# A change to a kernel

A Trainium2 kernel in Tile. Each change is traced through the code before it is run; then its result is given, and at the end why.

## The inputs

From the reference program:

~~~python
D_MODEL = 1024
BATCH = 1
SEQ = 512
DEPTH = 1
D_MIX = D_MODEL
D_RNN = D_MIX // 2
RNN_BLOCKS = 8
RNN_BW = D_RNN // RNN_BLOCKS
CONV_W = 4
RG_C = 8.0
D_ATT = D_MIX - D_RNN
HEAD_DIM = 64
N_HEADS = D_ATT // HEAD_DIM
Q_BLOCK = 128
D_FF = 2816
N_IN = 2 * D_RNN + 3 * D_ATT
EPS = 1e-6
kernel_name = "hybrid_rglru_stickbreaking_macaron"
_drawn_inputs = setup_inputs
def setup_inputs(seed: int = 0) -> dict:
    key = jax.random.key(seed)
    ks = jax.random.split(key, 24)
    f32 = jnp.float32
    def nrm(k, shape, scale):
        return jax.random.normal(k, shape, f32) * scale
    def gain(k, n):
        return 1.0 + 0.02 * jax.random.normal(k, (DEPTH, n), f32)
    a_base = jax.random.uniform(ks[13], (DEPTH, D_RNN), f32, 0.9, 0.999)
    s = a_base ** (1.0 / RG_C)
    rg_lambda = jnp.log(s) - jnp.log1p(-s)
    return {
        "x": nrm(ks[0], (BATCH, SEQ, D_MODEL), 1.0),
        "ffn1_norm": gain(ks[1], D_MODEL),
        "ffn1_w_gate": nrm(ks[2], (DEPTH, D_MODEL, D_FF), D_MODEL ** -0.5),
        "ffn1_w_up": nrm(ks[3], (DEPTH, D_MODEL, D_FF), D_MODEL ** -0.5),
        "ffn1_w_down": nrm(ks[4], (DEPTH, D_FF, D_MODEL), D_FF ** -0.5),
        "mix_norm": gain(ks[5], D_MODEL),
        "w_in": nrm(ks[6], (DEPTH, D_MODEL, N_IN), D_MODEL ** -0.5),
        "conv_w": nrm(ks[7], (DEPTH, CONV_W, D_RNN), CONV_W ** -0.5),
        "conv_b": nrm(ks[8], (DEPTH, D_RNN), 0.01),
        "rg_w_a": nrm(ks[9], (DEPTH, RNN_BLOCKS, RNN_BW, RNN_BW), RNN_BW ** -0.5),
        "rg_b_a": nrm(ks[10], (DEPTH, D_RNN), 0.01),
        "rg_w_x": nrm(ks[11], (DEPTH, RNN_BLOCKS, RNN_BW, RNN_BW), RNN_BW ** -0.5),
        "rg_b_x": nrm(ks[12], (DEPTH, D_RNN), 0.01),
        "rg_lambda": rg_lambda,
        "q_norm": gain(ks[14], HEAD_DIM),
        "k_norm": gain(ks[15], HEAD_DIM),
        "rnn_out_norm": gain(ks[16], D_RNN),
        "attn_out_norm": gain(ks[17], D_ATT),
        "w_out": nrm(ks[18], (DEPTH, D_MIX, D_MODEL), D_MIX ** -0.5),
        "ffn2_norm": gain(ks[19], D_MODEL),
        "ffn2_w_gate": nrm(ks[20], (DEPTH, D_MODEL, D_FF), D_MODEL ** -0.5),
        "ffn2_w_up": nrm(ks[21], (DEPTH, D_MODEL, D_FF), D_MODEL ** -0.5),
        "ffn2_w_down": nrm(ks[22], (DEPTH, D_FF, D_MODEL), D_FF ** -0.5),
    }
def setup_inputs(seed=0):
    import zlib
    import numpy as np
    out = dict(_drawn_inputs(seed))
    spreads = {}
    factors = {'ffn1_norm': 5.355,
     'mix_norm': 2.892,
     'rg_b_a': 64.0,
     'rg_b_x': 64.0,
     'q_norm': 8.0,
     'k_norm': 8.0,
     'rnn_out_norm': 133.124,
     'attn_out_norm': 137.052,
     'ffn2_norm': 30.559,
     'conv_b': 6.765}
    for name, (base, spread) in spreads.items():
        noise = np.random.default_rng([zlib.crc32(name.encode()), seed]).standard_normal(out[name].shape)
        drawn = base * np.exp(spread * noise) if base else spread * noise
        out[name] = __import__('jax').numpy.asarray(drawn.astype(out[name].dtype))
    for name, factor in factors.items():
        out[name] = (out[name] * factor).astype(out[name].dtype)
    return out
~~~

## The kernel

This version passes the check below.

~~~python
from contextlib import ExitStack, nullcontext
import concourse.bass as bass
import concourse.tile as tile
from concourse import mybir
from concourse.masks import make_identity
from concourse._compat import with_exitstack
F32 = mybir.dt.float32
F32R = mybir.dt.float32r
BF16 = mybir.dt.bfloat16
AF = mybir.ActivationFunctionType
ALU = mybir.AluOpType
PSUM = bass.MemoryType.PSUM
P = 128
T = 512
D = 1024
KD = D // P
DFF = 2816
NF = DFF // P
DR = 512
NJ = DR // P
NB = T // P
HD = 64
NH = 8
EPS = 1e-6
RG_C = 8.0
CHUNKS = [8, 7, 7]
WARM = 9
WEIGH = (1, 4, 5, 7, 9, 10, 13, 15, 16, 19)
FILL = (4, 8, 12, 16)
REST = (18, 23, 23)
C_G1, C_GM, C_G2 = 0, 8, 16
C_CW, C_CB, C_BA, C_BX, C_LAM = 24, 40, 44, 48, 52
C_RN, C_AN, C_QN, C_KN = 56, 60, 64, 65
NVEC = 66
@with_exitstack
def hybrid_layer_kernel(
    ctx: ExitStack,
    tc: tile.TileContext,
    xT: bass.AP,
    vecs: bass.AP,
    wg1: bass.AP,
    wu1: bass.AP,
    wd1: bass.AP,
    w_rg: bass.AP,
    w_qkv: bass.AP,
    bd_a: bass.AP,
    bd_x: bass.AP,
    w_out: bass.AP,
    wg2: bass.AP,
    wu2: bass.AP,
    wd2: bass.AP,
    out: bass.AP,
):
    nc = tc.nc
    const = ctx.enter_context(tc.tile_pool(name="const", bufs=1))
    wpool = ctx.enter_context(tc.tile_pool(name="wpool", bufs=3))
    xpool = ctx.enter_context(tc.tile_pool(name="xpool", bufs=1))
    stat = ctx.enter_context(tc.tile_pool(name="stat", bufs=2))
    banks = {}
    def psum(name, **tags):
        if banks:
            banks.pop("stack").close()
        banks["stack"] = ExitStack()
        banks["pool"] = banks["stack"].enter_context(
            tc.tile_pool(name=f"ps_{name}", bufs=1, space=PSUM, reuse_waits="tile")
        )
        banks["tags"] = tags
    def f32(ap):
        return ap.bitcast(F32)
    def bank(name, tag="b"):
        return banks["pool"].tile([P, T], F32, tag=tag, name=name, bufs=banks["tags"][tag])
    mhalf = const.tile([P, 8], F32, tag="mhalf", name="mhalf")
    nc.vector.memset(mhalf, -0.5)
    warm = const.tile([P, 8], F32, tag="warm", name="warm")
    nc.scalar.activation(warm, mhalf, AF.Sigmoid)
    vec = const.tile([P, NVEC], F32, tag="vec", name="vec")
    nc.sync.dma_start(vec, vecs)
    zero = const.tile([P, 1], F32, tag="zero", name="zero")
    nc.vector.memset(zero, 0.0)
    ones = const.tile([P, P], F32, tag="ones", name="ones")
    nc.vector.memset(ones, 1.0)
    ident = const.tile([P, P], F32, tag="ident", name="ident")
    make_identity(nc, ident)
    fut = const.tile([P, P], F32, tag="fut", name="fut")
    nc.vector.memset(fut, 0.0)
    nc.gpsimd.affine_select(
        out=fut, in_=fut, pattern=[[-1, P]], compare_op=ALU.is_gt, fill=-1e30, base=0, channel_multiplier=1
    )
    ident_b = const.tile([P, P], BF16, tag="ident_b", name="ident_b")
    nc.vector.tensor_copy(ident_b, ident)
    fut_b = const.tile([P, P], BF16, tag="fut_b", name="fut_b")
    nc.vector.tensor_copy(fut_b, fut)
    x = [xpool.tile([P, T], F32, tag=f"x{k}", name=f"x{k}") for k in range(KD)]
    def weights(src, name, n=KD * P):
        raw = wpool.tile([P, n], F32, tag="wr", name=f"r_{name}")
        nc.sync.dma_start(raw, src)
        hi = wpool.tile([P, n], F32R, tag="wh", name=f"h_{name}")
        nc.scalar.copy(hi, raw)
        lo = wpool.tile([P, n], F32R, tag="wl", name=f"l_{name}")
        nc.vector.tensor_sub(lo, raw, f32(hi))
        return hi, lo
    def weights_early(*args):
        with tc.high_priority(offset=200):
            return weights(*args)
    def mm3(out_, wh, wl, ah, al, start, stop):
        nc.tensor.matmul(out_, wh, ah, start=start, stop=False)
        nc.tensor.matmul(out_, wh, al, start=False, stop=False)
        nc.tensor.matmul(out_, wl, ah, start=False, stop=stop)
    class Normed:
        def __init__(self, name):
            self.name = name
            self.h, self.l = [], []
            self.acc = None
        def add(self, xk, gain, j):
            n = self.name
            h = xpool.tile([P, T], F32R, tag="xh", name=f"xh_{n}{j}", bufs=8)
            nc.scalar.activation(h, xk, AF.Copy, scale=gain)
            l = xpool.tile([P, T], F32R, tag="xl", name=f"xl_{n}{j}", bufs=8)
            nc.vector.scalar_tensor_tensor(
                l, xk, gain, f32(h), op0=ALU.mult, op1=ALU.subtract
            )
            self.h.append(h)
            self.l.append(l)
        def square(self, xk, j):
            n = self.name
            if self.acc is None:
                self.acc = stat.tile([P, T], F32, tag="sqa", name=f"sqa_{n}", bufs=1)
                nc.scalar.activation(self.acc, xk, AF.Square)
            else:
                sq = stat.tile([P, T], F32, tag="sq", name=f"sq_{n}{j}")
                nc.scalar.activation(sq, xk, AF.Square)
                nc.gpsimd.tensor_add(self.acc, self.acc, sq)
        def rsqrt(self, dim):
            n = self.name
            pt = bank(f"pst_{n}", "y")
            for b in range(NB):
                self.summed = nc.tensor.matmul(
                    pt[:, b : b + 1],
                    self.acc[:, b * P : (b + 1) * P],
                    ones[:, 0:1],
                    start=True,
                    stop=True,
                )
            m = stat.tile([P, NB], F32, tag="m", name=f"m_{n}")
            nc.vector.tensor_scalar(
                m, pt[:, 0:NB], 1.0 / dim, EPS, op0=ALU.mult, op1=ALU.add
            )
            r = stat.tile([P, NB], F32, tag="r", name=f"r_{n}")
            nc.gpsimd.tensor_tensor(r, m, mhalf[:, 0:NB], op=ALU.pow)
            self.r = r
        def spread(self):
            n, r = self.name, self.r
            pt = bank(f"psr_{n}", "y")
            for b in range(NB):
                self.spreading = nc.tensor.transpose(
                    pt[:, b * P : (b + 1) * P], r[:, b : b + 1].to_broadcast([P, P]), ident
                )
            rb = stat.tile([P, T], F32, tag="rb", name=f"rb_{n}", bufs=1)
            nc.scalar.copy(rb, pt)
            self.rb = rb
    def ffn(name, xn, wg, wu, wd, first, done):
        with tc.tile_pool(name=f"ffn_{name}", bufs=2, reuse_waits="tile") as fp:
            def products(f, between=None):
                n = f"{name}{f}"
                gh, gl = weights(wg[f], f"g{n}")
                uh, ul = weights(wu[f], f"u{n}")
                pg, pu = bank(f"pg{n}"), bank(f"pu{n}")
                for pt, wh, wl in ((pg, gh, gl), (pu, uh, ul)):
                    for k in range(KD):
                        s = slice(k * P, (k + 1) * P)
                        mm3(pt, wh[:, s], wl[:, s], xn.h[k], xn.l[k], k == 0, k == KD - 1)
                    if between and pt is pg:
                        between()
                return pg, pu
            ahead = first() if first else [products(0)]
            xn.rsqrt(D)
            ahead.append(products(len(ahead), xn.spread))
            rb = xn.rb
            f0 = 0
            for c, nf in enumerate(CHUNKS):
                hh, hl = [], []
                for f in range(f0, f0 + nf):
                    n = f"{name}{f}"
                    pg, pu = ahead[f] if f < len(ahead) else products(f)
                    g = fp.tile([P, T], F32, tag="g", name=f"gg{n}")
                    nc.vector.tensor_mul(g, pg, rb)
                    sg = fp.tile([P, T], F32, tag="sg", name=f"sg{n}")
                    nc.scalar.activation(sg, g, AF.Sigmoid)
                    u = fp.tile([P, T], F32, tag="u", name=f"uu{n}")
                    nc.vector.tensor_mul(u, pu, rb)
                    nc.vector.tensor_mul(u, u, g)
                    h = fp.tile([P, T], F32, tag="h", name=f"hf{n}")
                    nc.vector.tensor_mul(h, u, sg)
                    h_h = fp.tile([P, T], F32R, tag="hh", name=f"hh{n}", bufs=9)
                    nc.scalar.copy(h_h, h)
                    h_l = fp.tile([P, T], F32R, tag="hl", name=f"hl{n}", bufs=9)
                    nc.vector.tensor_sub(h_l, h, f32(h_h))
                    hh.append(h_h)
                    hl.append(h_l)
                last = c == len(CHUNKS) - 1
                for k in range(KD):
                    n = f"{name}{c}_{k}"
                    wh, wl = weights(wd[k, :, f0 * P : (f0 + nf) * P], f"d{n}", nf * P)
                    cuts = (0, T // 2, T) if last and done is None and k == KD - 1 else (0, T)
                    for t0, t1 in zip(cuts, cuts[1:]):
                        t = slice(t0, t1)
                        pt = bank(f"pd{n}_{t0}")
                        for i in range(nf):
                            s = slice(i * P, (i + 1) * P)
                            mm3(pt[:, t], wh[:, s], wl[:, s], hh[i][:, t], hl[i][:, t], i == 0, i == nf - 1)
                        nc.vector.scalar_tensor_tensor(
                            x[k][:, t], pt[:, t], 0.5, x[k][:, t], op0=ALU.mult, op1=ALU.add
                        )
                        if last and done is None:
                            nc.sync.dma_start(out[:, k, t], x[k][:, t])
                    if last and done is not None:
                        done(k)
                f0 += nf
    psum("ffn_a", b=6, y=2)
    pt = bank("warm")
    for _ in range(WARM):
        nc.tensor.matmul(pt[:, :P], ones, ones, start=True, stop=True)
    n1 = Normed("a")
    def first_products():
        with tc.tile_pool(name="first", bufs=1, reuse_waits="tile") as fi:
            ws = [(wg1, 0), (wu1, 0), (wg1, 1), (wu1, 1)]
            raw, hi, lo, pts = [], [], [], []
            last = None
            for i in range(len(ws)):
                raw.append(fi.tile([P, KD * P], F32, tag=f"wr{i}", name=f"first_r{i}"))
                hi.append(fi.tile([P, KD * P], F32R, tag=f"wh{i}", name=f"first_h{i}"))
                lo.append(fi.tile([P, KD * P], F32R, tag=f"wl{i}", name=f"first_l{i}"))
                pts.append(bank(f"first_p{i}"))
            for kk in range(KD // 2):
                s = slice(2 * kk * P, (2 * kk + 2) * P)
                nc.sync.dma_start(x[2 * kk], xT[:, 2 * kk, :])
                for i, (w, f) in enumerate(ws):
                    nc.sync.dma_start(raw[i][:, s], w[f][:, s])
                nc.sync.dma_start(x[2 * kk + 1], xT[:, 2 * kk + 1, :])
            for kk in range(KD // 2):
                s = slice(2 * kk * P, (2 * kk + 2) * P)
                ks = (2 * kk, 2 * kk + 1)
                for k in ks:
                    n1.add(x[k], vec[:, C_G1 + k : C_G1 + k + 1], k)
                    if k == ks[0]:
                        nc.vector.tensor_copy(hi[0][:, s], raw[0][:, s])
                        for i in range(1, len(ws)):
                            copied = nc.scalar.copy(hi[i][:, s], raw[i][:, s])
                            last = copied if kk == 1 else last
                        for i in range(len(ws)):
                            nc.vector.tensor_sub(lo[i][:, s], raw[i][:, s], f32(hi[i][:, s]))
                for k in ks:
                    s = slice(k * P, (k + 1) * P)
                    for wp, xp in ((hi, n1.h), (hi, n1.l), (lo, n1.h)):
                        for i in range(len(ws)):
                            nc.tensor.matmul(
                                pts[i],
                                wp[i][:, s],
                                xp[k],
                                start=k == 0 and wp is hi and xp is n1.h,
                                stop=k == KD - 1 and wp is lo,
                            )
            with tc.issue_after(last.ins):
                for k in range(KD):
                    n1.square(x[k], k)
        return [(pts[0], pts[1]), (pts[2], pts[3])]
    nm = Normed("m")
    def into(norm, c):
        def done(k):
            norm.add(x[k], vec[:, c + k : c + k + 1], k)
            norm.square(x[k], k)
        return done
    ffn("a", n1, wg1, wu1, wd1, first_products, into(nm, C_GM))
    mix = ctx.enter_context(ExitStack())
    mp = mix.enter_context(tc.tile_pool(name="mix", bufs=2, reuse_waits="tile"))
    lam = vec[:, C_LAM : C_LAM + NJ]
    sm = [mp.tile([P, NJ], F32, tag=f"lam{i}", name=f"lam{i}", bufs=1) for i in range(5)]
    nc.scalar.activation(sm[0], lam, AF.Abs)
    nc.scalar.activation(sm[0], sm[0], AF.Sigmoid, scale=-1.0)
    nc.vector.tensor_scalar(sm[1], sm[0], -1.0, 2.0, op0=ALU.mult, op1=ALU.add)
    nc.vector.reciprocal(sm[1], sm[1])
    nc.vector.tensor_mul(sm[1], sm[1], sm[0])
    nc.vector.tensor_mul(sm[2], sm[1], sm[1])
    nc.vector.tensor_scalar(sm[3], sm[2], 1.0 / 17, 1.0 / 15, op0=ALU.mult, op1=ALU.add)
    for d in (13, 11, 9, 7, 5, 3, 1):
        nc.vector.tensor_mul(sm[3], sm[3], sm[2])
        nc.vector.tensor_scalar_add(sm[3], sm[3], 1.0 / d)
    nc.vector.tensor_mul(sm[3], sm[3], sm[1])
    nc.vector.tensor_scalar(sm[4], lam, -1.0, 0.0, op0=ALU.mult, op1=ALU.max)
    nc.vector.scalar_tensor_tensor(sm[4], sm[3], 2.0, sm[4], op0=ALU.mult, op1=ALU.add)
    half_c = mp.tile([P, NJ], F32, tag="half_c", name="half_c", bufs=1)
    nc.vector.tensor_scalar_mul(half_c, sm[4], RG_C / 2)
    neg_c = mp.tile([P, NJ], F32, tag="neg_c", name="neg_c", bufs=1)
    nc.vector.tensor_scalar_mul(neg_c, sm[4], -RG_C)
    gq = mp.tile([P, 1], F32, tag="gq", name="gq", bufs=1)
    nc.vector.tensor_scalar_mul(gq, vec[:, C_QN : C_QN + 1], HD**-0.5)
    gk = vec[:, C_KN : C_KN + 1]
    def blockdiag(src, name):
        raw = wpool.tile([P, NJ * P], F32, tag="wr", name=f"bd{name}")
        nc.sync.dma_start(raw, src)
        hi = rp.tile([P, NJ * P], F32R, tag=f"bdh{name}", name=f"bdh{name}", bufs=1)
        nc.scalar.copy(hi, raw)
        lo = rp.tile([P, NJ * P], F32R, tag=f"bdl{name}", name=f"bdl{name}", bufs=1)
        nc.vector.tensor_sub(lo, raw, f32(hi))
        return hi, lo
    def v1(c):
        return vec[:, c : c + 1]
    rnn = ExitStack()
    rp = rnn.enter_context(tc.tile_pool(name="rnn", bufs=1, reuse_waits="tile"))
    tau = rp.tile([P, NJ, T], F32, tag="tau", name="tau")
    dec = rp.tile([P, NJ, T], F32, tag="dec", name="dec")
    ix, gel, conv = [], [], []
    def project(j, between=None):
        pts = []
        for c, n in ((j, "xr"), (NJ + j, "ga")):
            wh, wl = weights_early(w_rg[c], f"{n}{j}")
            pt = bank(f"p{n}{j}")
            for k in range(KD):
                s = slice(k * P, (k + 1) * P)
                mm3(pt, wh[:, s], wl[:, s], nm.h[k], nm.l[k], k == 0, k == KD - 1)
            pts.append(pt)
            if between and n == "xr":
                between()
        return pts
    def convolve(j, pr, pg):
        xr = rp.tile([P, T + 3], F32, tag="xr", name=f"xr{j}")
        nc.vector.memset(xr[:, 0:3], 0.0)
        nc.vector.tensor_mul(xr[:, 3:], pr, nm.rb)
        g = rp.tile([P, T], F32, tag=f"gel{j}", name=f"gel{j}")
        nc.vector.tensor_mul(g, pg, nm.rb)
        xc = rp.tile([P, T], F32, tag="xc", name=f"xc{j}", bufs=2)
        nc.gpsimd.tensor_scalar(
            xc, xr[:, 3:], v1(C_CW + 3 * NJ + j), v1(C_CB + j), op0=ALU.mult, op1=ALU.add
        )
        for w in range(3):
            nc.vector.scalar_tensor_tensor(
                xc, xr[:, w : w + T], v1(C_CW + w * NJ + j), xc, op0=ALU.mult, op1=ALU.add
            )
        xch = rp.tile([P, T], F32R, tag="xch", name=f"xch{j}", bufs=2)
        nc.scalar.copy(xch, xc)
        xcl = rp.tile([P, T], F32R, tag="xcl", name=f"xcl{j}", bufs=2)
        nc.vector.tensor_sub(xcl, xc, f32(xch))
        conv.append((xc, xch, xcl))
        g2 = rp.tile([P, T], F32, tag="g2", name=f"g2{j}")
        nc.scalar.activation(g2, g, AF.Square)
        k0 = 2.0 * (2.0 / 3.141592653589793) ** 0.5
        nc.gpsimd.tensor_scalar(g2, g2, k0 * 0.044715, k0, op0=ALU.mult, op1=ALU.add)
        nc.gpsimd.tensor_mul(g2, g2, g)
        nc.scalar.activation(g2, g2, AF.Sigmoid)
        nc.gpsimd.tensor_mul(g, g, g2)
        gel.append(g)
    def gate(j):
        xc, xch, xcl = conv[j]
        s = slice(j * P, (j + 1) * P)
        pa = bank(f"pa{j}")
        mm3(pa, bah[:, s], bal[:, s], xch, xcl, True, True)
        px = bank(f"px{j}")
        mm3(px, bxh[:, s], bxl[:, s], xch, xcl, True, True)
        nc.scalar.activation(dec[:, j, :], pa, AF.Sigmoid, bias=v1(C_BA + j))
        nc.scalar.activation(tau[:, j, :], dec[:, j, :], AF.Tanh, scale=half_c[:, j : j + 1])
        i = rp.tile([P, T], F32, tag=f"ix{j}", name=f"ix{j}")
        box["gate"] = nc.scalar.activation(i, px, AF.Sigmoid, bias=v1(C_BX + j))
        nc.gpsimd.tensor_mul(i, i, xc)
        ix.append(i)
    yrh, yrl = [], []
    box = {}
    yn = Normed("r")
    def recur():
        with tc.issue_after(box["gate"].ins):
            for j in range(NJ):
                nc.scalar.activation(dec[:, j, :], dec[:, j, :], AF.Exp, scale=neg_c[:, j : j + 1])
        last = nc.scalar.activation(tau, tau, AF.Sqrt)
        with tc.issue_after(last.ins):
            nc.scalar.activation(warm, mhalf, AF.Sigmoid)
        for j in range(NJ):
            nc.vector.tensor_mul(ix[j], ix[j], tau[:, j, :])
            nc.vector.scalar_tensor_tensor(
                ix[j], dec[:, j, :], 1.0, ix[j], op0=ALU.add, op1=ALU.mult
            )
            nc.vector.tensor_tensor_scan(
                tau[:, j, :], dec[:, j, :], ix[j], 0.0, op0=ALU.mult, op1=ALU.add
            )
            nc.gpsimd.tensor_mul(gel[j], gel[j], tau[:, j, :])
    def rnn_out():
        for j in range(NJ):
            h = xpool.tile([P, T], F32R, tag="xh", name=f"yrh{j}", bufs=8)
            nc.scalar.activation(h, gel[j], AF.Copy, scale=v1(C_RN + j))
            l = xpool.tile([P, T], F32R, tag="xl", name=f"yrl{j}", bufs=8)
            nc.vector.scalar_tensor_tensor(
                l, gel[j], v1(C_RN + j), f32(h), op0=ALU.mult, op1=ALU.subtract
            )
            yrh.append(h)
            yrl.append(l)
            yn.square(gel[j], j)
    qkT = {}
    for n in "qk":
        for p in "hl":
            qkT[n + p] = mp.tile([P, NJ, T], F32R, tag=f"{n}T{p}", name=f"{n}T{p}", bufs=1)
    v = []
    def project_qkv(c, n, between):
        pts = [bank(f"p{n}{b}", "y" if n == "k" and b < 2 else "b") for b in range(NB)]
        done = 0
        for kk in range(KD // 2):
            wh, wl = weights_early(w_qkv[c, kk], f"{n}{kk}")
            ks = (2 * kk, 2 * kk + 1)
            order = [(k, b) for k in ks for b in range(NB)]
            if kk == KD // 2 - 1:
                order = [(k, b) for b in range(NB) for k in ks]
            for k, b in order:
                t = slice(b * P, (b + 1) * P)
                s = slice((k % 2) * DR, (k % 2 + 1) * DR)
                mm3(pts[b], nm.h[k][:, t], nm.l[k][:, t], wh[:, s], wl[:, s], k == 0, k == KD - 1)
                done += 1
                if done in between:
                    between[done]()
        return pts
    def heads(ap):
        return ap.rearrange("p (h d) -> p h d", h=NH)
    def norm_heads(n, pts):
        nats = []
        for b in range(NB):
            rb = nm.r[:, b : b + 1]
            sq = rp.tile([P, DR], F32, tag="nsq", name=f"nsq{n}{b}", bufs=1)
            nc.scalar.activation(sq, pts[b], AF.Square, scale=rb)
            m = stat.tile([P, NH], F32, tag="m8", name=f"m8{n}{b}")
            nc.vector.tensor_reduce(m, heads(sq), axis=mybir.AxisListType.X, op=ALU.add)
            nc.vector.tensor_scalar(m, m, 1.0 / HD, EPS, op0=ALU.mult, op1=ALU.add)
            r = stat.tile([P, NH], F32, tag="r8", name=f"r8{n}{b}")
            nc.gpsimd.tensor_tensor(r, m, mhalf, op=ALU.pow)
            nat = rp.tile([P, DR], F32, tag=("xch", "xcl")[b % 2], name=f"nat{n}{b}", bufs=2)
            nc.vector.scalar_tensor_tensor(
                heads(nat),
                heads(pts[b]),
                rb,
                r.unsqueeze(2).to_broadcast([P, NH, HD]),
                op0=ALU.mult,
                op1=ALU.mult,
            )
            nats.append(nat)
        return nats
    def turn(n, nats):
        for b, nat in enumerate(nats):
            pt = bank(f"pt{n}{b}", "b" if n == "q" else "y")
            for j in range(NJ):
                s = slice(j * P, (j + 1) * P)
                nc.tensor.transpose(pt[:, s], nat[:, s], ident)
            gain = gq if n == "q" else gk
            dh = qkT[n + "h"][:, :, b * P : (b + 1) * P]
            dl = qkT[n + "l"][:, :, b * P : (b + 1) * P]
            src = pt.rearrange("p (j t) -> p j t", j=NJ)
            nc.scalar.activation(dh, src, AF.Copy, scale=gain)
            nc.vector.scalar_tensor_tensor(
                dl, src, gain, f32(dh), op0=ALU.mult, op1=ALU.subtract
            )
    pj = [project(0)]
    nm.rsqrt(D)
    pj.append(project(1, nm.spread))
    bah, bal = blockdiag(bd_a, "a")
    bxh, bxl = blockdiag(bd_x, "x")
    convolve(0, *pj[0])
    pj.append(project(2))
    convolve(1, *pj[1])
    gate(0)
    pj.append(project(3))
    convolve(2, *pj[2])
    gate(1)
    convolve(3, *pj[3])
    pq = project_qkv(0, "q", {8: lambda: gate(2), 16: lambda: gate(3)})
    nq = norm_heads("q", pq)
    pk = project_qkv(1, "k", {8: recur, 24: lambda: turn("q", nq)})
    nk = norm_heads("k", pk)
    pv = project_qkv(2, "v", {8: rnn_out, 27: lambda: turn("k", nk)})
    for b in range(NB):
        rb = nm.r[:, b : b + 1]
        v.append(mp.tile([P, DR], F32, tag=f"v{b}", name=f"v{b}", bufs=1))
        nc.scalar.activation(v[b], pv[b], AF.Copy, scale=rb)
    rnn.close()
    psum("att", z=4, w=3, y=1)
    def project_out(k, c, yh, yl, norm, tag, after=None):
        wh, wl = weights_early(w_out[k, :, c * DR : (c + 1) * DR], f"o{c}_{k}", DR)
        pt = bank(f"po{c}_{k}", tag)
        with tc.issue_after(after.ins) if after else nullcontext():
            for j in range(NJ):
                s = slice(j * P, (j + 1) * P)
                mm3(pt, wh[:, s], wl[:, s], yh[j], yl[j], j == 0, j == NJ - 1)
        tmp = ap.tile([P, T], F32, tag="yo", name=f"yo{c}_{k}", bufs=2)
        nc.vector.tensor_mul(tmp, pt, norm.rb)
        nc.gpsimd.tensor_add(x[k], x[k], tmp)
    W = 3 * P
    with tc.tile_pool(name="att", bufs=2, reuse_waits="tile") as ap:
        beta = {}
        yah, yal = [], []
        na = Normed("t")
        def weigh(qbs, pair):
            pzs = [bank(f"pz{qbs[0]}_{h}", "z") for h in pair]
            col = 0
            parts = []
            for qb in qbs:
                n = (qb + 1) * P
                nn = max(n, 256)
                parts.append((col, n))
                both = None
                for a, b in (("qh", "kh"), ("qh", "kl"), ("ql", "kh")):
                    with tc.issue_after(both.ins) if both else nullcontext():
                        for pz, h in zip(pzs, pair):
                            j, rows = h // 2, slice((h % 2) * HD, (h % 2 + 1) * HD)
                            both = nc.tensor.matmul(
                                pz[:, col : col + nn],
                                qkT[a][rows, j, qb * P : (qb + 1) * P],
                                qkT[b][rows, j, :nn],
                                start=a + b == "qhkh",
                                stop=False,
                            )
                for pz in pzs:
                    nc.tensor.matmul(pz[:, col + n - P : col + n], ident_b, fut_b, start=False, stop=True)
                col += n
            for pz, h in zip(pzs, pair):
                u = f"{qbs[0]}_{h}"
                s = ap.tile([P, T], F32, tag="s", name=f"s{u}")
                nc.scalar.activation(s[:, :col], pz[:, :col], AF.Sigmoid, scale=-1.0)
                be = ap.tile([P, T], F32, tag="be", name=f"be{u}", bufs=5)
                nc.scalar.activation(be[:, :col], pz[:, :col], AF.Sigmoid)
                rest = ap.tile([P, T], F32, tag="rest", name=f"rest{u}")
                for c, n in parts:
                    nc.vector.tensor_tensor_scan(
                        rest[:, c : c + n - 1][:, ::-1],
                        s[:, c + 1 : c + n][:, ::-1],
                        zero.to_broadcast([P, n - 1]),
                        1.0,
                        op0=ALU.mult,
                        op1=ALU.add,
                    )
                for c, n in parts:
                    w = be[:, c : c + n - 1]
                    nc.vector.tensor_mul(w, w, rest[:, c : c + n - 1])
                beta[qbs, h] = be
        def turn_weights(qbs, h, wt):
            be = beta.pop((qbs, h))
            pw = bank(f"pw{qbs[0]}_{h}", "w")
            nb = sum(qb + 1 for qb in qbs)
            for b in range(nb):
                turned = nc.tensor.transpose(
                    pw[:, b * P : (b + 1) * P], be[:, b * P : (b + 1) * P], ident
                )
            turns.append(turned)
            c = 0
            for qb in qbs:
                n = qb + 1
                src = pw[:, c * P : (c + n) * P].rearrange("p (b q) -> p b q", b=n)
                first = max(qb - 2, 0) * P
                q = slice(qb * P - first, (qb + 1) * P - first)
                nc.scalar.copy(wt[:, first : first + 4 * W].rearrange("p (b q) -> p b q", b=4)[:, :n, q], src)
                c += n
        def attend(pair, py, ws):
            for b in range(NB):
                for i, h in enumerate(pair):
                    nc.tensor.matmul(
                        py[i * HD : (i + 1) * HD, b * P :],
                        v[b][:, h * HD : (h + 1) * HD],
                        ws[i][:, b * W + b * P : b * W + T],
                        start=b == 0,
                        stop=b == NB - 1,
                    )
        def take(j, py):
            gain = v1(C_AN + j)
            h = xpool.tile([P, T], F32R, tag="xh", name=f"yah{j}", bufs=8)
            nc.scalar.activation(h, py, AF.Copy, scale=gain)
            l = xpool.tile([P, T], F32R, tag="xl", name=f"yal{j}", bufs=8)
            nc.vector.scalar_tensor_tensor(l, py, gain, f32(h), op0=ALU.mult, op1=ALU.subtract)
            yah.append(h)
            yal.append(l)
            na.square(py, j)
        pairs = [(h, h + 1) for h in range(0, NH, 2)]
        units = []
        for pair in pairs:
            units += [((3,), pair), ((2,), pair), ((1, 0), pair)]
        turns = []
        steps, fresh = 0, iter(units)
        def ahead():
            unit = next(fresh, None)
            if unit:
                weigh(*unit)
        yn.rsqrt(DR)
        yn.spread()
        project_out(0, 0, yrh, yrl, yn, "w")
        todo = 1
        ahead()
        ahead()
        for j, pair in enumerate(pairs):
            ws = []
            for h in pair:
                ws.append(ap.tile([P, 4 * W + P], F32, tag="wt", name=f"wt{h}", bufs=4))
            for qbs in ((3,), (2,), (1, 0)):
                for h, w in zip(pair, ws):
                    turn_weights(qbs, h, w)
                    if steps in WEIGH:
                        ahead()
                    if steps in FILL:
                        project_out(todo, 0, yrh, yrl, yn, "z")
                        todo += 1
                    steps += 1
            py = bank(f"py{j}", "y")
            attend(pair, py, ws)
            take(j, py)
        na.rsqrt(DR)
        na.spread()
        for k, step in zip(range(todo, KD), REST):
            project_out(k, 0, yrh, yrl, yn, "z", turns[step])
        n2 = Normed("b")
        done = into(n2, C_G2)
        for k in range(KD):
            after = None if k < 2 else na.summed if k == 2 else na.spreading
            project_out(k, 1, yah, yal, na, "zw"[k % 2], after)
            done(k)
    mix.close()
    psum("ffn_b", b=6, y=2)
    ffn("b", n2, wg2, wu2, wd2, None, None)
    banks["stack"].close()
_INS = [
    "xT", "vecs", "wg1", "wu1", "wd1", "w_rg", "w_qkv", "bd_a", "bd_x", "w_out", "wg2", "wu2", "wd2",
]
def _layout(x, ffn1_norm, ffn1_w_gate, ffn1_w_up, ffn1_w_down, mix_norm, w_in,
            conv_w, conv_b, rg_w_a, rg_b_a, rg_w_x, rg_b_x, rg_lambda,
            q_norm, k_norm, rnn_out_norm, attn_out_norm, w_out,
            ffn2_norm, ffn2_w_gate, ffn2_w_up, ffn2_w_down):
    import numpy as np
    def cols(v):
        return np.asarray(v).reshape(-1, P).T
    def by_block(w):
        k, n = w.shape
        return w.reshape(k // P, P, n // P, P).transpose(2, 1, 0, 3).reshape(n // P, P, k)
    w = np.asarray(w_in)[0]
    qkv = w[:, 2 * DR :].reshape(KD // 2, 2, P, 3, DR).transpose(3, 0, 2, 1, 4)
    vecs = np.concatenate(
        [
            cols(ffn1_norm[0]), cols(mix_norm[0]), cols(ffn2_norm[0]), cols(conv_w[0]),
            cols(conv_b[0]), cols(rg_b_a[0]), cols(rg_b_x[0]), cols(rg_lambda[0]),
            cols(rnn_out_norm[0]), cols(attn_out_norm[0]),
            cols(np.tile(np.asarray(q_norm[0]), 2)), cols(np.tile(np.asarray(k_norm[0]), 2)),
        ],
        axis=1,
    )
    def blockdiag(b):
        b = np.asarray(b)[0]
        o = np.zeros((P, NJ, P), b.dtype)
        for n in range(2 * NJ):
            r = (n % 2) * HD
            o[r : r + HD, n // 2, r : r + HD] = b[n]
        return o.reshape(P, NJ * P)
    a = {
        "xT": np.asarray(x)[0].T.reshape(KD, P, T).transpose(1, 0, 2),
        "vecs": vecs,
        "w_rg": by_block(w[:, : 2 * DR]),
        "w_qkv": qkv.reshape(3, KD // 2, P, 2 * DR),
        "bd_a": blockdiag(rg_w_a),
        "bd_x": blockdiag(rg_w_x),
        "w_out": by_block(np.asarray(w_out)[0]),
        "wg1": by_block(np.asarray(ffn1_w_gate)[0]),
        "wu1": by_block(np.asarray(ffn1_w_up)[0]),
        "wd1": by_block(np.asarray(ffn1_w_down)[0]),
        "wg2": by_block(np.asarray(ffn2_w_gate)[0]),
        "wu2": by_block(np.asarray(ffn2_w_up)[0]),
        "wd2": by_block(np.asarray(ffn2_w_down)[0]),
    }
    return {n: np.ascontiguousarray(a[n]) for n in _INS}
def kernel(**inputs):
    import numpy as np
    import concourse.bacc as bacc
    from concourse.bass_utils import run_bass_kernel_spmd
    laid = _layout(**inputs)
    nc = bacc.Bacc("TRN2", target_bir_lowering=False, num_devices=1)
    arrays, args = {}, []
    for name in _INS:
        a = laid[name]
        arrays[f"in_{name}"] = a
        args.append(nc.dram_tensor(f"in_{name}", a.shape, mybir.dt.from_np(a.dtype), kind="ExternalInput").ap())
    args.append(nc.dram_tensor("out_yT", (P, KD, T), F32, kind="ExternalOutput").ap())
    with tile.TileContext(nc, schedule_with_timeline_sim=True) as tc:
        hybrid_layer_kernel(tc, *args)
    r = run_bass_kernel_spmd(nc, [arrays], core_ids=[0])
    y = np.asarray(r.results[0]["out_yT"])
    return np.ascontiguousarray(y.transpose(1, 0, 2).reshape(D, T).T.reshape(1, T, D))
~~~

## The check

Each version is built for the chip and then run in the instruction-level simulator with its race detector on. The run must end, and the outputs must be finite and agree with the reference within bounds. A version can fail by a data race, a semaphore race, a deadlock, NaN or inf, wrong values, a read of memory that it has not written, or a refusal by the build. The simulator fills memory that was never written with NaN and refuses most reads of bytes that still belong to an earlier tile. Tile gives a tile its slot at its first write; tiles of one tag take their slots in the order in which the code first writes them, while other ready work may be reordered; a deadlock over slots is found when the kernel is built.

## Change 1, to the kernel above

~~~diff
--- before.py
+++ after.py
@@ -23,7 +23,8 @@
 NH = 8
 EPS = 1e-6
 RG_C = 8.0
-CHUNKS = [8, 7, 7]
+CHUNKS = [6, 6, 6, 4]
+TH = T // 2
 WARM = 9
 WEIGH = (1, 4, 5, 7, 9, 10, 13, 15, 16, 19)
 FILL = (4, 8, 12, 16)
@@ -94,9 +95,11 @@
     def weights(src, name, n=KD * P):
         raw = wpool.tile([P, n], F32, tag="wr", name=f"r_{name}")
         nc.sync.dma_start(raw, src)
-        hi = wpool.tile([P, n], F32R, tag="wh", name=f"h_{name}")
+        return parts(raw, name, n)
+    def parts(raw, name, n):
+        hi = wpool.tile([P, n], F32R, tag="wh", name=f"h_{name}", bufs=4)
         nc.scalar.copy(hi, raw)
-        lo = wpool.tile([P, n], F32R, tag="wl", name=f"l_{name}")
+        lo = wpool.tile([P, n], F32R, tag="wl", name=f"l_{name}", bufs=4)
         nc.vector.tensor_sub(lo, raw, f32(hi))
         return hi, lo
     def weights_early(*args):
@@ -159,64 +162,127 @@
             nc.scalar.copy(rb, pt)
             self.rb = rb
     def ffn(name, xn, wg, wu, wd, first, done):
+        def products(f, between=None):
+            n = f"{name}{f}"
+            gh, gl = weights(wg[f], f"g{n}")
+            uh, ul = weights(wu[f], f"u{n}")
+            pg, pu = (bank(f"{p}{n}", "y" if between else "b") for p in ("pg", "pu"))
+            for pt, wh, wl in ((pg, gh, gl), (pu, uh, ul)):
+                for k in range(KD):
+                    s = slice(k * P, (k + 1) * P)
+                    mm3(pt, wh[:, s], wl[:, s], xn.h[k], xn.l[k], k == 0, k == KD - 1)
+                if between and pt is pg:
+                    between()
+            return pg, pu
+        ahead = first() if first else [products(0)]
+        xn.rsqrt(D)
+        ahead.append(products(len(ahead), xn.spread))
+        rb = xn.rb
         with tc.tile_pool(name=f"ffn_{name}", bufs=2, reuse_waits="tile") as fp:
-            def products(f, between=None):
+            def hidden(f, out_):
                 n = f"{name}{f}"
-                gh, gl = weights(wg[f], f"g{n}")
-                uh, ul = weights(wu[f], f"u{n}")
-                pg, pu = bank(f"pg{n}"), bank(f"pu{n}")
-                for pt, wh, wl in ((pg, gh, gl), (pu, uh, ul)):
-                    for k in range(KD):
-                        s = slice(k * P, (k + 1) * P)
-                        mm3(pt, wh[:, s], wl[:, s], xn.h[k], xn.l[k], k == 0, k == KD - 1)
-                    if between and pt is pg:
-                        between()
-                return pg, pu
-            ahead = first() if first else [products(0)]
-            xn.rsqrt(D)
-            ahead.append(products(len(ahead), xn.spread))
-            rb = xn.rb
+                if f == len(ahead):
+                    ahead.append(products(f))
+                pg, pu = ahead[f]
+                g = fp.tile([P, T], F32, tag="g", name=f"gg{n}")
+                nc.vector.tensor_mul(g, pg, rb)
+                sg = fp.tile([P, T], F32, tag="sg", name=f"sg{n}")
+                nc.scalar.activation(sg, g, AF.Sigmoid)
+                u = fp.tile([P, T], F32, tag="u", name=f"uu{n}")
+                nc.vector.tensor_mul(u, pu, rb)
+                nc.vector.tensor_mul(u, u, g)
+                nc.vector.tensor_mul(out_, halves(u), halves(sg))
+            def halves(ap):
+                return ap.rearrange("p (c t) -> p c t", c=2)
+            def operands(f, i):
+                n = f"{name}{f}"
+                b = fp.tile([P, 8, TH], F32, tag="b", name=f"b{n}")
+                hidden(f, b[:, 0:2, :][:, ::-1, :])
+                hidden(f + 1, b[:, 2:4, :])
+                nc.vector.tensor_sub(
+                    b[:, 4:8:2, :], b[:, 1:4:2, :], b[:, 0:1, :].to_broadcast([P, 2, TH])
+                )
+                for o, t, m in ((5, 4, 3), (7, 5, 2)):
+                    nc.vector.scalar_tensor_tensor(
+                        b[:, o, :], b[:, t, :], -1.0, b[:, m, :], op0=ALU.mult, op1=ALU.subtract
+                    )
+                h = fp.tile([P, 7, TH], F32R, tag=f"bh{i}", name=f"bh{n}", bufs=1)
+                l = fp.tile([P, 7, TH], F32R, tag=f"bl{i}", name=f"bl{n}", bufs=1)
+                for c in (slice(0, 3), slice(3, 7)):
+                    r = b[:, c.start + 1 : c.stop + 1, :]
+                    nc.scalar.copy(h[:, c, :], r)
+                    nc.vector.tensor_sub(l[:, c, :], r, f32(h[:, c, :]))
+                return h, l
+            B11, B21, B22, T1, T2, T3, T4 = range(7)
+            def down(k, col, m, bs, last):
+                n = f"{name}{col}_{k}"
+                w = m * P
+                raw = fp.tile([P, 4, w], F32, tag="wd", name=f"rd{n}")
+                nc.sync.dma_start(raw, wd[k, :, 4 * col * P : 4 * col * P + 4 * w])
+                sums = fp.tile([P, 4, w], F32, tag="ws", name=f"sd{n}")
+                nc.vector.tensor_add(
+                    sums[:, 1:3, :], raw[:, 2:3, :].to_broadcast([P, 2, w]), raw[:, 0:4:3, :][:, ::-1, :]
+                )
+                nc.vector.tensor_add(sums[:, 0, :], raw[:, 0, :], sums[:, 1, :])
+                nc.vector.tensor_add(sums[:, 3, :], raw[:, 1, :], sums[:, 0, :])
+                flat = "p s w -> p (s w)"
+                ws = []
+                for src in (raw[:, 0:2, :], sums[:, 0:2, :], sums[:, 2:4, :], raw[:, 3:4, :]):
+                    c = src.shape[1]
+                    ws.append(parts(src.rearrange(flat), f"d{n}_{len(ws)}", c * w))
+                banks_ = [bank(f"pd{n}_{c}", "y")[:, :TH] for c in range(2)]
+                lo_, hi_ = x[k], x[k + KD // 2]
+                def product(pt, group, half, b, start):
+                    wh, wl = ws[group]
+                    for i in range(m):
+                        s = slice((half * m + i) * P, (half * m + i + 1) * P)
+                        bh, bl = bs[i][0][:, b, :], bs[i][1][:, b, :]
+                        for q, (p, a) in enumerate(((wh, bh), (wh, bl), (wl, bh))):
+                            nc.tensor.matmul(
+                                pt, p[:, s], a, start=start and i == 0 and q == 0,
+                                stop=i == m - 1 and q == 2, skip_group_check=True,
+                            )
+                def collect(pt, xk, half, by):
+                    t = slice(half * TH, (half + 1) * TH)
+                    nc.vector.scalar_tensor_tensor(
+                        xk[:, t], pt, by, xk[:, t], op0=ALU.mult, op1=ALU.add
+                    )
+                u, v = banks_
+                steps = [
+                    [(u, 0, 0, B11, True), (lo_, 0, 0.5)],
+                    [(v, 0, 1, B21, True), (lo_, 0, 0.5)],
+                    [(u, 1, 0, T2, False), (lo_, 1, 0.5)],
+                    [(v, 1, 1, T1, True), (hi_, 1, -0.5)],
+                    [(u, 2, 0, T3, False), (hi_, 1, -0.5)],
+                    [(v, 2, 1, B22, False), (lo_, 1, 0.5)],
+                    [(u, 3, 0, T4, False), (hi_, 0, -0.5)],
+                ]
+                for p, c in steps:
+                    def step(p=p, c=c):
+                        product(*p)
+                        collect(p[0], *c)
+                    yield step
             f0 = 0
             for c, nf in enumerate(CHUNKS):
-                hh, hl = [], []
-                for f in range(f0, f0 + nf):
-                    n = f"{name}{f}"
-                    pg, pu = ahead[f] if f < len(ahead) else products(f)
-                    g = fp.tile([P, T], F32, tag="g", name=f"gg{n}")
-                    nc.vector.tensor_mul(g, pg, rb)
-                    sg = fp.tile([P, T], F32, tag="sg", name=f"sg{n}")
-                    nc.scalar.activation(sg, g, AF.Sigmoid)
-                    u = fp.tile([P, T], F32, tag="u", name=f"uu{n}")
-                    nc.vector.tensor_mul(u, pu, rb)
-                    nc.vector.tensor_mul(u, u, g)
-                    h = fp.tile([P, T], F32, tag="h", name=f"hf{n}")
-                    nc.vector.tensor_mul(h, u, sg)
-                    h_h = fp.tile([P, T], F32R, tag="hh", name=f"hh{n}", bufs=9)
-                    nc.scalar.copy(h_h, h)
-                    h_l = fp.tile([P, T], F32R, tag="hl", name=f"hl{n}", bufs=9)
-                    nc.vector.tensor_sub(h_l, h, f32(h_h))
-                    hh.append(h_h)
-                    hl.append(h_l)
+                bs = [operands(f0 + 2 * i, i) for i in range(nf // 2)]
+                f0 += nf
                 last = c == len(CHUNKS) - 1
-                for k in range(KD):
-                    n = f"{name}{c}_{k}"
-                    wh, wl = weights(wd[k, :, f0 * P : (f0 + nf) * P], f"d{n}", nf * P)
-                    cuts = (0, T // 2, T) if last and done is None and k == KD - 1 else (0, T)
-                    for t0, t1 in zip(cuts, cuts[1:]):
-                        t = slice(t0, t1)
-                        pt = bank(f"pd{n}_{t0}")
-                        for i in range(nf):
-                            s = slice(i * P, (i + 1) * P)
-                            mm3(pt[:, t], wh[:, s], wl[:, s], hh[i][:, t], hl[i][:, t], i == 0, i == nf - 1)
-                        nc.vector.scalar_tensor_tensor(
-                            x[k][:, t], pt[:, t], 0.5, x[k][:, t], op0=ALU.mult, op1=ALU.add
-                        )
-                        if last and done is None:
-                            nc.sync.dma_start(out[:, k, t], x[k][:, t])
-                    if last and done is not None:
-                        done(k)
-                f0 += nf
-    psum("ffn_a", b=6, y=2)
+                if not last:
+                    ahead.append(products(f0))
+                for k in range(0, KD // 2, 2):
+                    two = [list(down(k + i, (f0 - nf) // 2, nf // 2, bs, last)) for i in range(2)]
+                    for r in (slice(0, 2), slice(2, 4), slice(4, 6), slice(6, 7)):
+                        for steps in two:
+                            for step in steps[r]:
+                                step()
+                    if last:
+                        for i in range(2):
+                            for kk in (k + i, k + i + KD // 2):
+                                if done is None:
+                                    nc.sync.dma_start(out[:, kk, :], x[kk])
+                                else:
+                                    done(kk)
+    psum("ffn_a", b=4, y=4)
     pt = bank("warm")
     for _ in range(WARM):
         nc.tensor.matmul(pt[:, :P], ones, ones, start=True, stop=True)
@@ -613,7 +679,7 @@
             project_out(k, 1, yah, yal, na, "zw"[k % 2], after)
             done(k)
     mix.close()
-    psum("ffn_b", b=6, y=2)
+    psum("ffn_b", b=4, y=4)
     ffn("b", n2, wg2, wu2, wd2, None, None)
     banks["stack"].close()
 _INS = [
@@ -629,6 +695,15 @@
     def by_block(w):
         k, n = w.shape
         return w.reshape(k // P, P, n // P, P).transpose(2, 1, 0, 3).reshape(n // P, P, k)
+    def by_pairs(w):
+        b = by_block(w).reshape(KD, P, NF, P)
+        o, f0 = [], 0
+        for nf in CHUNKS:
+            order = [f0 + i for i in (*range(0, nf, 2), *range(1, nf, 2))]
+            half = [b[c : c + KD // 2][:, :, order].reshape(KD // 2, P, nf * P) for c in (0, KD // 2)]
+            o += half
+            f0 += nf
+        return np.concatenate(o, axis=2)
     w = np.asarray(w_in)[0]
     qkv = w[:, 2 * DR :].reshape(KD // 2, 2, P, 3, DR).transpose(3, 0, 2, 1, 4)
     vecs = np.concatenate(
@@ -657,10 +732,10 @@
         "w_out": by_block(np.asarray(w_out)[0]),
         "wg1": by_block(np.asarray(ffn1_w_gate)[0]),
         "wu1": by_block(np.asarray(ffn1_w_up)[0]),
-        "wd1": by_block(np.asarray(ffn1_w_down)[0]),
+        "wd1": by_pairs(np.asarray(ffn1_w_down)[0]),
         "wg2": by_block(np.asarray(ffn2_w_gate)[0]),
         "wu2": by_block(np.asarray(ffn2_w_up)[0]),
-        "wd2": by_block(np.asarray(ffn2_w_down)[0]),
+        "wd2": by_pairs(np.asarray(ffn2_w_down)[0]),
     }
     return {n: np.ascontiguousarray(a[n]) for n in _INS}
 def kernel(**inputs):
~~~

### Trace

1. The hunks, in order.
   - `CHUNKS` becomes `[6, 6, 6, 4]` and `TH` is 256.
   - `weights` is split into `weights` and `parts`. Tags `wh` and `wl` go from 3 to 4 buffers.
   - `ffn` is rewritten. `products` moves outside the pool `fp`. New names are `hidden`, `operands` (tags `b`, `bh{i}`, `bl{i}`) and `down` (tags `wd`, `ws`, two `y` banks, seven products).
   - `psum("ffn_a", b=6, y=2)` becomes `b=4, y=4`.
   - `psum("ffn_b", ...)` changes the same way.
   - `_layout` gains `by_pairs` for `wd1` and `wd2`.

2. Chunks and layout. 6+6+6+4 = 22 = `NF`. `by_pairs` orders a chunk of 6 as f0+0,2,4,1,3,5. For each half of the output blocks it makes nf·128 columns, so a chunk spans 2·nf·128 columns. `down` reads from `4 * col * P` for `4 * w`, with `col = (f0 - nf) // 2` and `w = m * P`. For chunk 1, f0 − nf = 6 and col = 3, so the start is 12·128, equal to 2·6·128. The length is 12·128. For the last chunk col = 9, the start is 36·128 and the end 44·128 = 2·2816. The indices close, and the four groups are A11, A12 (even and odd f of block k), then A21, A22 (block k+4).

3. Algebra. `b` is written by `hidden(f, b[:, 0:2, :][:, ::-1, :])`, so slot 0 = B12 and slot 1 = B11. Slot 2 = B21 and slot 3 = B22. Slots 4 and 6 are slots 1 and 3 minus slot 0: B11−B12 and B22−B12. Slot 5 = −slot 4 − slot 3 = B12−B11−B22, and slot 7 = −slot 5 − slot 2 = B11+B22−B12−B21. Indices 0..6 after dropping slot 0 are B11, B21, B22, T1 = slot 4, T2 = slot 5, T3 = slot 6, T4 = slot 7, which agrees with `B11, B21, B22, T1, T2, T3, T4 = range(7)`.
   Sums: `sums[1]` = A21+A22 and `sums[2]` = A21−... need a check: the second operand is `raw[:, 0:4:3, :][:, ::-1, :]`, that is A22 then A11, each added to A21. So sums[1] = A21+A22, sums[2] = A21+A11, sums[0] = A11+A21+A22 and sums[3] = A12+sums[0]. The layout would have to carry a sign for the standard Winograd form, so test it directly.

4. Does the first quadrant hold? `lo_` half 0 receives A11·B11 + A12·B21, which is right. The bank u after step 3 is P = A11·B11 + sums[0]·T2; groups are (raw0, raw1), (sums0, sums1), (sums2, sums3), (raw3). `lo_` half 1 receives P + (v = sums[1]·T1 + sums[3]·B22). The B22 coefficient is −A11−A21−A22 + A11+A12+A21+A22 = A12. The B11 coefficient is A11 − sums[0] + sums[1] = 0. The B12 coefficient is sums[0] − sums[1] = A11. Right. `hi_` half 1 receives −(v after step 4) − (P + sums[2]·T3): B22 gives sums[0] − sums[2] = A22; B12 gives sums[1] − sums[0] + sums[2] = A21; B11 gives −sums[1] − A11 + sums[0] = 0. Right. `hi_` half 0 receives −(P + sums[2]·T3 + A22·T4): B21 gives A22; B11 gives −A11 + sums[0] − A22 = A21; B12 gives −sums[0] + sums[2] + A22 = 0; B22 gives sums[0] − sums[2] − A22 = 0. The values close.

5. Is reading `u` in the middle of its accumulation legal? The Trainium skill's page "PSUM — Partial Sum Buffer" allows a synchronised read of a partial sum inside a group. Each `y` tile has a bank to itself, so no other `start` clears its bits. This closes.

6. Do the weight slots in `down` jam? Two calls of `down` write eight `wh` tiles with 4 buffers. The second call's first tile needs the first call's group 0, which steps 0 and 1 finish. The steps are interleaved by group in the same order, so each slot frees before it is needed. The `y` banks number 2 + 2 = 4. This closes inside `ffn`.

7. SBUF in `ffn`, in KiB: wpool 12+16+16 = 44, xpool 48, stat about 8, const about 2.5, `fp` 12 (g, sg, u) + 16 (b) + 42 (bh, bl) + 24 (wd, ws) = 94. The sum is about 197, below 208. The recurrent phase sums to 44+48+8+2.5, plus `mp` 40 and `rp` 58, about 201. Neither is within 5 KiB of the limit.

8. The `psum("ffn_a", b=4, y=4)` hunk. The banks total 8, which fits. Who else uses this pool? No `psum` call stands between it and `psum("att", ...)`, so `project`, `gate`, `project_qkv` and `turn` all draw on it. Tag `b` there shrinks from 6 to 4.

9. Is tag `b` still enough in `project_qkv(0, "q", {8: lambda: gate(2), 16: lambda: gate(3)})`? For n = "q" the tag expression `"y" if n == "k" and b < 2 else "b"` gives `b` for all four tiles. The first eight `mm3` calls (kk = 0, k = 0 and 1) write pq0..pq3, so those four hold all 4 slots. Then `gate(2)` opens `pa2 = bank("pa2")`, the fifth `b` tile, first written after them. It needs one of pq0..pq3 released.

10. What releases pq0? Its readers are in `norm_heads("q", pq)`: the Square activation, and the `scalar_tensor_tensor` that writes `nat`. The remaining pq matmuls may be scheduled past the stalled gate, so the question is whether `nat` can be written. `nat` is taken from `rp` with `tag=("xch", "xcl")[b % 2]`, `bufs=2`.
    - Tag `xch` in write order is xch0, xch1, xch2, xch3, then natq0. The two slots hold xch2 and xch3 when natq0 comes.
    - xch2's last reader is `mm3(px, bxh[:, s], bxl[:, s], xch, xcl, True, True)` in `gate(2)`. xch3's is the same in `gate(3)`.
    - Tag `xcl` is the same: natq1 needs xcl2 or xcl3.

11. The ring closes. `pa2` waits for a pq bank. Each pq bank waits for its `nat` write: pq0 and pq2 on `xch`, pq1 and pq3 on `xcl`. The first `nat` of each tag waits for gate 2 or gate 3 to read `xch`/`xcl`. Gate 2 waits for `pa2`, and gate 3's banks come after it in tag `b`. No reordering helps, since the order within a tag is fixed. With `b=6`, `pa2` and `px2` had the two spare slots, and `pa3`/`px3` reused them after the gate 2 activations; that spare pair is gone.

12. Could an earlier refusal come first? The new vector operands are SBUF views with unit or reversed steps, GpSimd gets no PSUM operand, and the `TH`-wide outputs fit one bank. Nothing found there is illegal. The forecast is that the schedule stops in the q projection on slots of `b`, `xch` and `xcl`, found at build on every schedule. No other fault was found in the changed arithmetic.

Verdict before the run: it deadlocks (chance of passing: 4 in 100).

### Result

The version deadlocked.

~~~text
DeadlockException: Deadlock detected!
Tile pa2_3823 (needed by I-3824, InstMatmult from kernel.py::109) is waiting for a slot of tag 'b' of pool 'ps_ffn_a' (bufs=4); all of that tag's slots are held by pq0_3789, pq1_3790, pq2_3791, pq3_3792.
Tile natq0_3946 (needed by I-3947, InstTensorScalarPtr from kernel.py::497) is waiting for a slot of tag 'xch' of pool 'rnn' (bufs=2); all of that tag's slots are held by xch2_3746, xch3_3779.
Tile h_v0_4191 (needed by I-4192, InstTensorCopy from kernel.py::101) is waiting for a slot of tag 'wh' of pool 'wpool' (bufs=4); all of that tag's slots are held by h_k0_3981, h_k1_4033, h_k2_4063, h_k3_4121.
Tile r8q2_3962 (needed by I-3963, InstTensorTensor from kernel.py::495) is waiting for a slot of tag 'r8' of pool 'stat' (bufs=2); all of that tag's slots are held by r8q0_3944, r8q1_3953.
Tile natq1_3955 (needed by I-3956, InstTensorScalarPtr from kernel.py::497) is waiting for a slot of tag 'xcl' of pool 'rnn' (bufs=2); all of that tag's slots are held by xcl2_3748, xcl3_3781.
Tile r_v3_4306 (needed by I-4307, InstDMACopy from kernel.py::97) is waiting for a slot of tag 'wr' of pool 'wpool' (bufs=3); all of that tag's slots are held by r_v0_4189, r_v1_4246, r_v2_4276.
Tile m8k0_4151 (needed by I-4152, InstTensorReduce from kernel.py::492) is waiting for a slot of tag 'm8' of pool 'stat' (bufs=2); all of that tag's slots are held by m8q2_3959, m8q3_3968.
Tile nsqk1_4158 (needed by I-4159, InstActivation from kernel.py::490) is waiting for a slot of tag 'nsq' of pool 'rnn' (bufs=1); all of that tag's slots are held by nsqk0_4149.
If the tiles on a line above must be live at the same time, raise bufs= for their tag or give some of them another tag.
  line 753, in kernel: with tile.TileContext(nc, schedule_with_timeline_sim=True) as tc:
~~~

## Trying a fix

Steps 9 to 11 found this ring: `pa2` lacks a slot of `b` (bufs=4), held by `pq0`..`pq3`; `natq0`/`natq1` lack `xch2`/`xcl2`. The mixer needs its own six-bank `b`. Separately, `done(kk)` runs 0, 4, 1, 5, so appended `nm.h` is misordered; storage must follow `j`.

~~~diff
--- before.py
+++ after.py
@@ -113,5 +113,5 @@
         def __init__(self, name):
             self.name = name
-            self.h, self.l = [], []
+            self.h, self.l = {}, {}
             self.acc = None
         def add(self, xk, gain, j):
@@ -123,6 +123,6 @@
                 l, xk, gain, f32(h), op0=ALU.mult, op1=ALU.subtract
             )
-            self.h.append(h)
-            self.l.append(l)
+            self.h[j] = h
+            self.l[j] = l
         def square(self, xk, j):
             n = self.name
@@ -338,4 +338,5 @@
         return done
     ffn("a", n1, wg1, wu1, wd1, first_products, into(nm, C_GM))
+    psum("mix", b=6, y=2)
     mix = ctx.enter_context(ExitStack())
     mp = mix.enter_context(tc.tile_pool(name="mix", bufs=2, reuse_waits="tile"))
~~~

The new pool gives `pa2` and `px2` two slots beside `pq0`..`pq3`, as in the passing kernel, while both feed-forward parts keep four `y` banks. Six plus two is still eight. Keys `j` make `nm.h[k]` match weight slice k despite the paired completion order. SBUF is untouched at about 201 of 208 KiB. The remaining risks are that total, the untested products after the first stop, and rounding in their sums and differences. Chance of passing: 85 in 100.

The patched version passed the check.

The run confirms that with both edits the build finds no cycle over slots and the values are within bounds; it was not run on a chip. The six-bank `psum` call cures the ring, and the keys keep slice k with x[k]. No run tested either edit alone. The products stay. The mixer gets no more than two `y` banks. Separate tags for `nat`, or `done(kk)` called in ascending order, would be other places; neither was run, and four `nat` tiles of 2 KiB each on top of about 201 KiB might not fit in 208.

## Why change 1 failed

The deciding rule, from the stated check: tiles of one tag take slots in code order, and a tile waits until a slot is released. Before the change, `b=6` left two banks for `gate(2)` while the q projection held its four.

The second fault has a rule of its own: a list filled by `append` is indexed by call order. `done(k)` used to run in ascending k, so `nm.h[k]` held x[k]; the paired order of the change breaks that, and storing by `j` restores it. By the code, mending the banks alone would leave most weight slices of the mixer multiplied with the wrong x block.

On a chip. The build stops while the instructions are being ordered, so no program exists and nothing reaches a chip.

The trace in hindsight. The forecast of a deadlock was right, by the real cause. Steps 9 to 11 decided it, and they hold.

Step 12 is false where it says "The new vector operands are SBUF views with unit or reversed steps". `collect` reads the PSUM tile `pt`, `b[:, 1:4:2, :]` steps by two, `raw[:, 0:4:3, :][:, ::-1, :]` steps by three, and two operands are broadcasts. None of these was refused.

The trace also missed a fault outside the products: `done(kk)` runs in order 0, 4, 1, 5, 2, 6, 3, 7 while `add` appends, so `nm.h[1]` holds x[4]. Wrong values would likely follow; no run had the banks mended and this fault left in.

The recounts in steps 2 to 4 and 7 hold. The deadlock settled nothing about the values; the patched version, which keeps those products and that layout, agreed with the reference.

To carry over. When a change cuts the banks of a PSUM tag, follow that pool to its next `psum` call and count the tiles live together in every later user, including what each bank's release waits for. When it reorders calls that append to a list, check every place that indexes the list.
